# A change to a kernel

A Trainium2 kernel in Tile for eight cores. Each change is traced through the code before it is run; then its result is given, and at the end why.

## The inputs

From the reference program:

~~~python
D_MODEL = 1024
BATCH = 1
SEQ = 1024
DEPTH = 2
GRID_W = 64
CTX_LEN = 256
HEAD_DIM = 64
BLOCK = 128
WINDOW = 128
ATTN_SCALE = HEAD_DIM ** -0.5
ROPE_THETA = 10000.0
AXIS_FREQS = HEAD_DIM // 4
A_HEADS = 4
A_KV_HEADS = 2
B_HEADS = 4
B_KV_HEADS = 2
C_HEADS = 8
C_HEAD_DIM = 64
C_INNER = C_HEADS * C_HEAD_DIM
C_GROUPS = 2
C_STATE = 128
C_CONV = 5
C_CHUNK = 128
C_CONV_CH = C_INNER + 2 * C_GROUPS * C_STATE
MIX_WIDTH = (A_HEADS + B_HEADS) * HEAD_DIM + C_INNER
PROJ_SIZES = (A_HEADS * HEAD_DIM, A_KV_HEADS * HEAD_DIM, A_KV_HEADS * HEAD_DIM,
              B_HEADS * HEAD_DIM, B_KV_HEADS * HEAD_DIM, B_KV_HEADS * HEAD_DIM,
              C_INNER, C_CONV_CH, 2 * C_HEADS)
IN_COLS = sum(PROJ_SIZES)
D_FF = -(-8 * D_MODEL // (3 * 256)) * 256
DEEPNORM_ALPHA = (2 * DEPTH) ** 0.25
DEEPNORM_BETA = (8 * DEPTH) ** -0.25
LN_EPS = 1e-5
RMS_EPS = 1e-6
F32 = jnp.float32
kernel_name = 'hybrid_hymba_dit_prefix_block'
_drawn_inputs = setup_float32
def setup_float32(seed: int = 0) -> dict:
    key = jax.random.key(0)
    ks = jax.random.split(key, 23)
    nrm = lambda k, shape, scale: jax.random.normal(k, shape, F32) * scale
    dt0 = jnp.exp(jax.random.uniform(ks[13], (DEPTH, 2, C_HEADS), F32, math.log(1e-3), math.log(1e-1)))
    return {
        'x': nrm(ks[0], (BATCH, SEQ, D_MODEL), 1.0),
        'c': nrm(ks[1], (BATCH, D_MODEL), 1.0),
        'ctx': nrm(ks[2], (BATCH, CTX_LEN, D_MODEL), 1.0),
        'c_ctx': nrm(ks[3], (D_MODEL,), 1.0),
        'w_ada': nrm(ks[4], (DEPTH, D_MODEL, 6 * D_MODEL), 0.5 * D_MODEL ** -0.5),
        'b_ada': nrm(ks[5], (DEPTH, 6 * D_MODEL), 0.01),
        'w_in': nrm(ks[6], (DEPTH, D_MODEL, IN_COLS), D_MODEL ** -0.5),
        'sink': nrm(ks[7], (DEPTH, A_HEADS), 0.5),
        'q_gain': 1.0 + nrm(ks[8], (DEPTH, HEAD_DIM), 0.02),
        'k_gain': 1.0 + nrm(ks[9], (DEPTH, HEAD_DIM), 0.02),
        'conv_w': nrm(ks[10], (DEPTH, C_CONV, C_CONV_CH), C_CONV ** -0.5),
        'conv_b': nrm(ks[11], (DEPTH, C_CONV_CH), 0.01),
        'a_log': jnp.log(jax.random.uniform(ks[12], (DEPTH, 2, C_HEADS), F32, 1.0, 16.0)),
        'dt_bias': dt0 + jnp.log(-jnp.expm1(-dt0)),
        'd_skip': 1.0 + nrm(ks[14], (DEPTH, C_HEADS), 0.02),
        'gnorm_w': 1.0 + nrm(ks[15], (DEPTH, C_INNER), 0.02),
        'w_out': nrm(ks[16], (DEPTH, MIX_WIDTH, D_MODEL), DEEPNORM_BETA * MIX_WIDTH ** -0.5),
        'ln1_g': 1.0 + nrm(ks[17], (DEPTH, D_MODEL), 0.02),
        'ln1_b': nrm(ks[18], (DEPTH, D_MODEL), 0.01),
        'ln2_g': 1.0 + nrm(ks[19], (DEPTH, D_MODEL), 0.02),
        'ln2_b': nrm(ks[20], (DEPTH, D_MODEL), 0.01),
        'w_gu': nrm(ks[21], (DEPTH, D_MODEL, 2 * D_FF), D_MODEL ** -0.5),
        'w_down': nrm(ks[22], (DEPTH, D_FF, D_MODEL), DEEPNORM_BETA * D_FF ** -0.5),
    }
def setup_float32(seed=0):
    import zlib
    import numpy as np
    out = dict(_drawn_inputs(seed))
    spreads = {}
    factors = {'ctx': 8.0,
     'c_ctx': 4.588,
     'b_ada': 8.0,
     'sink': 64.0,
     'q_gain': 8.0,
     'k_gain': 8.0,
     'conv_b': 8.0,
     'd_skip': 35.859,
     'gnorm_w': 30.076,
     'ln1_b': 4.07,
     'ln2_b': 4.028}
    for name, (base, spread) in spreads.items():
        noise = np.random.default_rng([zlib.crc32(name.encode()), seed]).standard_normal(out[name].shape)
        drawn = base * np.exp(spread * noise) if base else spread * noise
        out[name] = __import__('jax').numpy.asarray(drawn.astype(out[name].dtype))
    for name, factor in factors.items():
        out[name] = (out[name] * factor).astype(out[name].dtype)
    return out
def setup_inputs():
    return {k: jnp.asarray(v).astype(jnp.bfloat16) for k, v in setup_float32(0).items()}
~~~

## The kernel

This version passes the check below. Parts that the changes do not touch are left out, as marked.

~~~python
import numpy as np
import ml_dtypes
import concourse.bass as bass
import concourse.tile as tile
from concourse import mybir
BF = mybir.dt.bfloat16
F32 = mybir.dt.float32
F16 = mybir.dt.float16
ACT = mybir.ActivationFunctionType
OP = mybir.AluOpType
AX = mybir.AxisListType
ALL = ("core_a", "core_b", "hbm")
GROUPS = [list(range(8))]
D = 1024
KT = 8
NX = 128
NC = 32
NT = NX + NC
FF = 2816
NFF = FF // 128
ALPHA = 4.0 ** 0.25
NEG = -30000.0
PAY = 644
SEND = 264
XW = 168
CW = 164
C0 = 132
def input_shard_spec():
    return {
        "x": (None, ALL, None),
        "ctx": (None, ALL, None),
        "c": (None, ALL),
        "c_ctx": (ALL,),
        "w_ada": (None, ALL, None),
    }
# ... lines 36 to 75 left out
def kernel(tc, ins, outs):
# ... lines 77 to 81 left out
    t_f16 = nc.inline_tensor(f16np, name="cst_f16")
    t_bf = nc.inline_tensor(bfnp, name="cst_bf")
    t_core = nc.inline_tensor(corenp, name="cst_core")
    t_edge = nc.inline_tensor(edgenp, name="cst_edge")
    pid = nc.partition_id()
    with ExitStack() as st:
        cp = st.enter_context(tc.sbuf_pool(name="const", bufs=1))
# ... lines 89 to 92 left out
        def bank(name, shape, dt=F32):
            return pp.tile(shape, dt, name=name, tag="a")
        def bank2(name, shape, dt=F32):
            return pq.tile(shape, dt, name=name, tag="s")
        SHARE = {"PT1": "ffT", "bk2": "ax", "hs2": "snd", "hs4": "snd",
                 "lnsq": "mixT", "lnxn": "uT", "xjk": "jk", "cjk": "jk", "xn_in": "xgf", "cn_in": "cgf",
                 "cdd0": "cdd", "cdd1": "cdd", "cto0": "cxde0", "cto1": "cxde1", "xto0": "xxde0", "xto1": "xxde1",
                 "qksq": "xgn", "lnm2": "qkrs", "m1": "lnvar", "fo0": "xgm0", "fo1": "xgm1", "rT": "xp"}
        def S(name, shape, dt=F16, bufs=None):
            tag = SHARE.get(name, name)
            if bufs is None:
                return sp.tile(shape, dt, name=name, tag=tag)
            return sp.tile(shape, dt, name=name, tag=tag, bufs=bufs)
        V, SC, PE, GP, SP = nc.vector, nc.scalar, nc.tensor, nc.gpsimd, nc.sync
        phase = {"pre": None, "ops": []}
        NOSYNC = mybir.DependencyInfo(mybir.DependencyClass.NoSync, mybir.DependencyReason.DATA)
        def act_phase(which):
            p = SC.preload_act_table(ACT.Silu) if which == "silu" else \
                SC.preload_act_table_set("natural_log_exp_and_others")
            for o in phase["ops"]:
                tc.add_manual_dep(p.ins, o.ins.name, NOSYNC, reason="phase")
            phase["pre"], phase["ops"] = p, []
        def TA(*a, **k):
            o = SC.activation(*a, **k)
            if phase["pre"] is not None:
                tc.add_manual_dep(o.ins, phase["pre"].ins.name, NOSYNC, reason="phase")
            phase["ops"].append(o)
            return o
        craw = cp.tile([128, 2], BF, name="craw")
        SC.dma_start(out=craw[:, 0:1], in_=ins["c"].rearrange("o k -> k o"))
        SC.dma_start(out=craw[:, 1:2], in_=ins["c_ctx"].rearrange("(k o) -> k o", o=1))
# ... lines 124 to 126 left out
        def wtile(name):
            return wp.tile([128, 4096], BF, name=name, tag="w")
        ada0 = wtile("ada0")
        SP.dma_start(out=ada0[:, 0:2048], in_=ins["w_ada"][0, :, 0:2048])
        cbf = cp.tile([128, 384], BF, name="cbf")
        SP.dma_start(out=cbf[:], in_=t_bf[:, :])
        stc = cp.tile([96, 128], BF, name="stc")
        SP.dma_start(out=stc[:], in_=ins["b_ada"].rearrange("l (j p) -> (l j) p", p=128))
        SP.dma_start(out=xin[:], in_=ins["x"][0])
        SP.dma_start(out=cin[:], in_=ins["ctx"][0])
        cf = cp.tile([128, 1024], F16, name="cf")
        ccore = cp.tile([128, 768], F16, name="ccore")
        cedge = cp.tile([128, 2], F32, name="cedge")
        IDB, BLK, MEANB = cbf[:, 0:128], cbf[:, 128:256], cbf[:, 256:384]
        ID, GT, LT, LE, GE, ONES, MEAN, PERM = (cf[:, k * 128:(k + 1) * 128] for k in range(8))
        COS, SIN, MLQ, MRQ, MLT, MRT = (ccore[:, k * 128:(k + 1) * 128] for k in range(6))
        sta = cp.tile([96, 128], BF, name="sta")
        stb = cp.tile([96, 128], BF, name="stb")
        bcr = cp.tile([128, 88], BF, name="bcr")
        def load_conv_params():
            for i, nm in enumerate(("conv_b", "ln1_g", "ln1_b", "ln2_g", "ln2_b", "gnorm_w")):
                n = 8 if nm == "gnorm_w" else 16
                SP.dma_start(out=sta[16 * i:16 * i + n, :], in_=ins[nm].rearrange("l (j p) -> (l j) p", p=128))
            SP.dma_start(out=stb[0:80, :], in_=ins["conv_w"].rearrange("l k (j p) -> (l k j) p", p=128))
            for i, nm in enumerate(("q_gain", "k_gain")):
                for hh in range(2):
                    SP.dma_start(out=stb[80 + 2 * i:82 + 2 * i, hh * 64:hh * 64 + 64], in_=ins[nm][:, :])
        def load_bcast():
            SP.dma_start(out=bcr[:, 0:8], in_=ins["sink"].rearrange("l h -> (l h)").partition_broadcast(128))
            SP.dma_start(out=bcr[:, 8:24], in_=ins["d_skip"].rearrange("l h -> (l h)").partition_broadcast(128))
            SP.dma_start(out=bcr[:, 24:56], in_=ins["a_log"].rearrange("l d h -> (l d h)").partition_broadcast(128))
            SP.dma_start(out=bcr[:, 56:88], in_=ins["dt_bias"].rearrange("l d h -> (l d h)").partition_broadcast(128))
        def load_in(l):
            w = ins["w_in"][l].rearrange("(o p) c -> p o c", p=128)
            def ld(name, parts):
                t = wtile(name)
                v = t[:].rearrange("p (o c) -> p o c", o=KT)
                for (dst, src, n) in parts:
                    SP.dma_start(out=v[:, :, dst:dst + n], in_=w[:, :, src:src + n])
                return v
            dtw = cp.tile([128, KT, 16], BF, name=f"dtw{l}")
            x0 = ld(f"win_x0_{l}", [(0, 1536, 512)])
            if l == 0:
                SP.dma_start(out=cf[:], in_=t_f16[:, :])
            x1 = ld(f"win_x1_{l}", [(0, 2048, 512)])
            if l == 0:
                load_conv_params()
            SP.dma_start(out=dtw[:], in_=w[:, :, 2560:2576])
            kv = ld(f"win_kv_{l}", [(0, 256, 256), (256, 768, 256)])
            if l == 0:
                SP.dma_start(out=ccore[:], in_=t_core[bass.ds(pid, 1), :, :].rearrange("o p f -> (o p) f"))
                SP.dma_start(out=cedge[:], in_=t_edge[bass.ds(pid, 1), :, :].rearrange("o p f -> (o p) f"))
                load_bcast()
            z = ld(f"win_z_{l}", [(0, 1024, 512)])
            qn = ld(f"win_q_{l}", [(0, 0, 256), (256, 512, 256)])
            return (x0, x1, kv, z, qn), dtw
        def load_out(l):
            w = ins["w_out"][l].rearrange("(o p) c -> p o c", p=128)
            r = []
            for i in range(2):
                t = wtile(f"wout{l}_{i}")
                SP.dma_start(out=t[:].rearrange("p (o c) -> p o c", o=4), in_=w[:, 4 * i:4 * i + 4, :])
                r.append(t[:].rearrange("p (o c) -> p o c", o=4))
            return r
        def load_gu(l, i):
            w = ins["w_gu"][l].rearrange("(o p) c -> p o c", p=128)
            t = wtile(f"wgu{l}_{i}")
            v = t[:].rearrange("p (o g c) -> p o g c", o=KT, g=2)
            for g in range(2):
                SP.dma_start(out=v[:, :, g, :], in_=w[:, :, g * FF + i * 256:g * FF + (i + 1) * 256])
            return v
        def load_dn(l, i):
            w = ins["w_down"][l].rearrange("(o p) c -> p o c", p=128)
            t = wtile(f"wdn{l}_{i}")
            n = min(4, NFF - 4 * i)
            v = t[:].rearrange("p (o c) -> p o c", o=4)
            SP.dma_start(out=v[:, 0:n, :], in_=w[:, 4 * i:4 * i + n, :])
            return v
        w_in0 = load_in(0)
        eps_ln = cp.tile([128, 1], F32, name="eps_ln")
        V.memset(eps_ln[:], 1e-5)
        eps_rms = cp.tile([128, 1], F32, name="eps_rms")
        V.memset(eps_rms[:], 1e-6)
        one_c = cp.tile([128, 1], F32, name="one_c")
        V.memset(one_c[:], 1.0)
        csl = cp.tile([128, 2], F16, name="csl")
        TA(csl[:], craw[:], ACT.Silu)
        modv = [cp.tile([128, 48, 2], F32, name=f"modv{l}") for l in range(2)]
        def ada_matmuls(ps, wt, wcol, j0, n):
            for j in range(n):
                PE.matmul(ps[:, (j0 + j) * 2:(j0 + j) * 2 + 2], wt[:, wcol + j * 128:wcol + (j + 1) * 128], csl[:],
                          start=True, stop=True)
        def gather(dst, src, name):
            with tc.collective(replica_groups=GROUPS, shared_outs=[dst[:]], sems=1) as cc:
                (recv,) = cc.sems
                inc = cc.remote_dma_broadcast_einops(dst[:], src, remote_sem=recv, repeat="R p f -> S p R f")
                cc.wait_inc(recv, inc, acquire=[dst[:]])
        def alltoall(dst, src, name):
            with tc.collective(replica_groups=GROUPS, shared_outs=[dst[:]], sems=1) as cc:
                (recv,) = cc.sems
                inc = cc.remote_dma_broadcast_einops(dst[:], src, remote_sem=recv, rearrange="R P S F -> S P R F")
                cc.wait_inc(recv, inc, acquire=[dst[:]])
        psm = bank("psm", [128, 96])
        ada_matmuls(psm, ada0, 0, 0, 16)
        m0 = cp.tile([128, 32], F32, name="m0")
        V.tensor_copy(m0[:], psm[:, 0:32])
        mg0 = cp.tile([128, 8, 32], F32, name="mg0")
        gather(mg0, m0[:], "mod0")
        pcols = cp.tile([128, 272], F32, name="pcols")
# ... lines 236 to 247 left out
        def PC(nm, l, i=0, n=1):
            base = {"cb": l * 8, "g1": 16 + l * 8, "b1": 32 + l * 8, "g2": 48 + l * 8, "b2": 64 + l * 8, "gn": 80 + l * 4,
                    "cw": 88 + l * 40, "qg": 168 + l, "kg": 170 + l, "ba": 172 + l * 48}[nm]
            return pcols[:, base + i:base + i + n]
        def finish_mod(l, j0, j1, gathered):
            n = j1 - j0
            sl = modv[l][:, j0:j1, :]
            V.tensor_reduce(sl.rearrange("p j w -> p (j w)"), gathered.rearrange("p r f -> p f r"), axis=AX.X, op=OP.add)
            V.tensor_tensor(sl, sl, PC("ba", l, j0, n).unsqueeze(2).to_broadcast([128, n, 2]), OP.add)
        finish_mod(0, 0, 16, mg0[:])
# ... lines 258 to 263 left out
        ppa = bank("ppa", [128, 176], BF)
        PE.transpose(ppa[:, 0:88], sta[0:88, :], IDB[0:88, 0:88])
        PE.transpose(ppa[:, 88:172], stb[0:84, :], IDB[0:84, 0:84])
        V.tensor_copy(pcols[:, 0:172], ppa[:, 0:172])
        bcf = cp.tile([128, 88], F32, name="bcf")
        V.tensor_copy(bcf[:], bcr[:])
        aneg_ = cp.tile([128, 32], F32, name="aneg")
        sinkf = [bcf[:, l * 4:l * 4 + 4] for l in range(2)]
        dskip = [bcf[:, 8 + l * 8:16 + l * 8] for l in range(2)]
        aneg = [aneg_[:, l * 16:l * 16 + 16] for l in range(2)]
        dtb = [bcf[:, 56 + l * 16:72 + l * 16] for l in range(2)]
        sinkc = cp.tile([128, 1], F32, name="sinkc")
        for h in range(4):
            V.tensor_copy(sinkc[32 * h:32 * h + 32, :], sinkf[0][32 * h:32 * h + 32, h:h + 1])
        pay = cp.tile([128, PAY], F16, name="pay")
        GP.memset(pay[:], 1.0)
        cvn = cp.tile([128, 2, 4, 65], F16, name="cvn")
        GP.memset(cvn[:], 1.0)
        upx = [cp.tile([128, 4, 128], F16, name=f"upx{b}") for b in range(2)]
        upc = [cp.tile([128, 4, NC], F16, name=f"upc{b}") for b in range(2)]
        aoc2 = [cp.tile([128, 2, 64], F16, name=f"aoc{b}") for b in range(2)]
        for b in range(2):
            GP.memset(upx[b][:], 0.0)
            GP.memset(upc[b][:], 0.0)
            GP.memset(aoc2[b][:], 0.0)
        def layer_norm_T(rT, nt, og, ob, xout, hout, modl):
            sq = S("lnsq", [128, KT, NT], BF)
            stp = bank("lnst", [128, 2, nt])
# ... lines 292 to 331 left out
        def fold_mod(name, l_ln, og, ob, l_mod, jsc, jsh):
            g = cp.tile([128, KT, 2], F32, name=name + "g")
            b = cp.tile([128, KT, 2], F32, name=name + "b")
            sc = modv[l_mod][:, jsc:jsc + 8, :]
            V.tensor_tensor(g[:], sc, PC(og, l_ln, 0, 8).unsqueeze(2).to_broadcast([128, KT, 2]), OP.mult)
            V.tensor_tensor(b[:], sc, PC(ob, l_ln, 0, 8).unsqueeze(2).to_broadcast([128, KT, 2]), OP.mult)
            V.tensor_tensor(b[:], b[:], modv[l_mod][:, jsh:jsh + 8, :], OP.add)
            return g, b
        def make_dg(l):
            dg = S("dg", [128, 5, KT, 128], BF)
            for k in range(KT):
                for tp in range(5):
                    V.tensor_scalar(dg[:, tp, k, :], IDB, PC("cw", l, tp * 8 + k), None, OP.mult)
            return dg
# ... lines 346 to 348 left out
        dg = make_dg(0)
        for l in range(2):
            last = l == 1
            nq = NX if last else NT
            (wx0, wx1, wkv, wz, wqn), wdt = w_in0 if l == 0 else load_in(l)
            if l == 0:
                ada1 = wtile("ada1")
                SP.dma_start(out=ada1[:], in_=ins["w_ada"][0, :, 2048:6144])
                ada2 = wtile("ada2")
                SP.dma_start(out=ada2[:], in_=ins["w_ada"][1, :, 0:4096])
                ada3 = wtile("ada3")
                SP.dma_start(out=ada3[:, 0:2048], in_=ins["w_ada"][1, :, 4096:6144])
            wo = load_out(l)
# ... lines 362 to 380 left out
            psv = bank("psv", [128, 272])
# ... lines 382 to 436 left out
            wq = wtile(f"wqp{l}")[:].rearrange("p (o c) -> p o c", o=KT)
# ... lines 438 to 490 left out
                def bcast(ap):
                    return ap.unsqueeze(2).to_broadcast([P, 8, 64])
# ... lines 493 to 508 left out
            def rms_rs(sq, nn, shape, tag):
                pms = bank("pms", shape)
                PE.matmul(pms[:], BLK, sq, start=True, stop=True)
                rs = S(tag, shape, F32)
                TA(rs[:], pms[:], ACT.Ln, bias=eps_rms[:])
                TA(rs[:], rs[:], ACT.Exp, scale=-0.5)
                return rs
# ... lines 516 to 527 left out
            qrs = rms_rs(qsq[:, :, 0:nq], nq, [128, 2, nq], "qkrs")
# ... lines 529 to 531 left out
            for br in range(2):
# ... lines 533 to 538 left out
                for g in range(2):
                    pr = slice(64 * g, 64 * g + 64)
                    V.tensor_tensor(upx[br][pr, 2 * g:2 * g + 2, :], qt1[pr], qt2[pr], OP.add)
                    if not last:
                        GP.tensor_copy(upc[br][pr, 2 * g:2 * g + 2, :], uq[pr, br, :, NX:NT])
            nk = 2 if last else 4
            bk = S(f"bk{nk}", [128, 8, nk * 64], BF)
            cst = bk if nk == 4 else S("bk4", [128, 8, 256], BF)
            seqs = [[("c", i) for i in range(8)] + [("x", i) for i in range(8)],
                    [("c", 7 - i) for i in range(8)] + [("x", 7 - i) for i in range(8)]]
            def slot(s, dr):
                kind, i = s
                if kind == "c":
                    return cst[:, i, (2 + dr) * 64:(3 + dr) * 64]
                return bk[:, i, dr * 64:(dr + 1) * 64]
            for dr in range(2):
                GP.memset(slot(seqs[dr][0], dr), 0.0)
            for s_ in range(15):
                for dr in range(2):
                    a, b = seqs[dr][s_], seqs[dr][s_ + 1]
                    kf = (2 if a[0] == "c" else 0) + dr
                    V.scalar_tensor_tensor(slot(b, dr), slot(a, dr), rvf[:, a[1], 128 + kf:129 + kf],
                                           rv[:, a[1], kf * 64:(kf + 1) * 64], OP.mult, OP.add)
            hs = S(f"hs{nk}", [128, 8, nk * 64], BF)
            alltoall(hs, bk[:], f"hs{l}")
            def ssd_diag(P, c0, r, tagp):
                dtaf = r["dtaf"]
                psg = bank("psg", [P, 2, P])
                for g in range(2):
                    PE.matmul(psg[:, g, :], uT[:, 4 + g, c0:c0 + P], uT[:, 6 + g, c0:c0 + P], start=True, stop=True)
                Ms, xds = [], []
                for dr, msk, lhs in ((0, LE, GT), (1, GE, LT)):
                    xd = S(tagp + f"xd{dr}", [P, 8, 64], F16)
                    GP.tensor_tensor(xd[:], r["xs3"], r["dt"][:, dr * 8:dr * 8 + 8].unsqueeze(2).to_broadcast([P, 8, 64]),
                                     OP.mult)
                    xds.append(xd)
                    gm = S(tagp + f"gm{dr}", [P, 2, P], BF)
                    V.tensor_tensor(gm[:], psg[:], msk[0:P, 0:P].unsqueeze(1).to_broadcast([P, 2, P]), OP.mult)
                    dd = S(tagp + f"dd{dr}", [P, 8, P], F16)
                    for h in range(8):
                        GP.tensor_scalar(dd[:, h, :], msk[0:P, 0:P], dtaf[:, dr * 8 + h:dr * 8 + h + 1], None, OP.mult)
                    E = S(tagp + f"E{dr}", [P, 8, P], BF)
                    step = 4 if P == 128 else 8
                    for h0 in range(0, 8, step):
                        ps = bank("pseg", [P, step, P])
                        PE.matmul(ps[:], lhs[0:P, 0:P], dd[:, h0:h0 + step, :], start=True, stop=True)
                        TA(E[:, h0:h0 + step, :], ps[:], ACT.Exp)
                    for g in range(2):
                        V.tensor_tensor(E[:, 4 * g:4 * g + 4, :], E[:, 4 * g:4 * g + 4, :],
                                        gm[:, g, :].unsqueeze(1).to_broadcast([P, 4, P]), OP.mult)
                    Ms.append(E)
                t3 = S(tagp + "t3", [P, 8, 64], BF)
                GP.tensor_tensor(t3[:], r["xs3"], dskip[l][0:P, :].unsqueeze(2).to_broadcast([P, 8, 64]), OP.mult)
                r["Ms"], r["t3"], r["xd"] = Ms, t3, xds
            def ssd_out(P, c0, r, hs, kf, tagp, szt, mixT, m0):
                ee = r["ee"]
                ts = [r["t3"]]
                for dr in range(2):
                    po = bank("poff", [P, 8, 64])
                    for g in range(2):
                        PE.matmul(po[:, 4 * g:4 * g + 4, :], uT[:, 6 + g, c0:c0 + P],
                                  hs[:, 4 * g:4 * g + 4, (kf + dr) * 64:(kf + dr) * 64 + 64], start=True, stop=True)
                    t = S(tagp + f"to{dr}", [P, 8, 64], BF)
                    V.tensor_tensor(t[:], po[:], ee[:, 16 + dr * 8:24 + dr * 8].unsqueeze(2).to_broadcast([P, 8, 64]), OP.mult)
                    ts.append(t)
                py = bank("py", [P, 8, 64])
                PE.matmul(py[:], ID[0:P, 0:P], ts[0][:], start=True, stop=False)
                for h in range(8):
                    for dr in range(2):
                        PE.matmul(py[:, h, :], r["Ms"][dr][:, h, :], r["xd"][dr][:, h, :], start=False, stop=False)
                PE.matmul(py[:], ID[0:P, 0:P], ts[1][:], start=False, stop=False)
                PE.matmul(py[:], ID[0:P, 0:P], ts[2][:], start=False, stop=True)
                g_ = S(tagp + "gf", [P, 512], F32)
                V.tensor_tensor(g_[:], py[:].rearrange("p h d -> p (h d)"), szt[:], OP.mult)
                ms = S(tagp + "ms", [P, 2], F32)
                jk = S(tagp + "jk", [P, 512], BF)
                for g in range(2):
                    SC.activation(jk[:, g * 256:g * 256 + 256], g_[:, g * 256:g * 256 + 256], ACT.Square,
                                  accum_out=ms[:, g:g + 1])
                TA(ms[:], ms[:], ACT.Ln, scale=1.0 / 256.0, bias=eps_rms[0:P, :])
                TA(ms[:], ms[:], ACT.Exp, scale=-0.5)
                gn = S(tagp + "gn", [P, 512], F16)
                for g in range(2):
                    V.tensor_scalar(gn[:, g * 256:g * 256 + 256], g_[:, g * 256:g * 256 + 256], ms[:, g:g + 1], None, OP.mult)
                pt = bank("ptg", [128, 4, P], F16)
                for i in range(4):
                    PE.transpose(pt[:, i, :], gn[:, i * 128:(i + 1) * 128], ID[0:P, 0:P])
                for i in range(4):
                    if i % 2:
                        SC.mul(mixT[:, 4 + i, m0:m0 + P], pt[:, i, :], PC("gn", l, i))
                    else:
                        V.tensor_scalar(mixT[:, 4 + i, m0:m0 + P], pt[:, i, :], PC("gn", l, i), None, OP.mult)
            mixT = S("mixT", [128, KT, NT], F16)
# ... lines 632 to 644 left out
            for br in range(2):
                nxt = 3 if br == 0 else 8
                def kx(t):
                    if br == 0:
                        return own[:, 0:128] if t == 1 else kw[:, 0 if t == 0 else 1, 0:128]
                    return kvg[:, t, 258:386]
                def vx(g, t):
                    if br == 0:
                        if t == 1:
                            return own[:, 128 + 65 * g:193 + 65 * g]
                        return kw[:, 0 if t == 0 else 1, 128 + 65 * g:193 + 65 * g]
                    return kvg[:, t, 386 + 65 * g:451 + 65 * g]
# ... lines 657 to 688 left out
                PT = S(f"PT{br}", [128, nxt + 2, 4, 128], F16)
# ... lines 690 to 757 left out
            ssd_diag(128, 0, rx, "x")
            if not last:
                ssd_diag(NC, C0, rc, "c")
# ... lines 761 to 763 left out
            if l == 0:
                psm1 = bank("psm", [128, 96])
                ada_matmuls(psm1, ada1, 0, 0, 32)
                psm2 = bank("psm", [128, 96])
                ada_matmuls(psm2, ada2, 0, 0, 32)
                ada_matmuls(psm2, ada3, 0, 32, 16)
                m1 = cp.tile([128, 160], F32, name="m1")
                V.tensor_copy(m1[:, 0:64], psm1[:, 0:64])
                V.tensor_copy(m1[:, 64:160], psm2[:])
                mg1 = wtile("mg1")[:, 0:2560].bitcast(F32).rearrange("p (r f) -> p r f", r=8)
# ... lines 774 to 781 left out
                foldA["in1"] = fold_mod("in1", 0, "g2", "b2", 1, 8, 0)
            def residual(rT, ps, mts, gate_j, xres, nt):
                for i, mt in enumerate(mts):
                    V.scalar_tensor_tensor(rT[:, mt, 0:NX], ps[:, i, 0:NX], modv[l][:, gate_j + mt, 0:1],
                                           xres[:, mt, 0:NX], OP.mult, OP.add)
                    if nt > NX:
                        V.scalar_tensor_tensor(rT[:, mt, NX:NT], ps[:, i, NX:NT], modv[l][:, gate_j + mt, 1:2],
                                               xres[:, mt, NX:NT], OP.mult, OP.add)
# ... lines 790 to 804 left out
            for i in range(11):
                wg = load_gu(l, i)
# ... lines 807 to 820 left out
            wd = [load_dn(l, i) for i in range(6)]
# ... lines 822 to 830 left out
            if not last:
                xT = S("xres", [128, KT, NT], F16, bufs=2)
# ... lines 833 to 848 left out
~~~

## The check

Each version is built for the chip and then run in the instruction-level simulator with its race detector on. The run must end, and the outputs must be finite and agree with the reference within bounds. A version can fail by a data race, a semaphore race, a deadlock, NaN or inf, wrong values, a read of memory that it has not written, or a refusal by the build. The simulator fills memory that was never written with NaN and refuses most reads of bytes that still belong to an earlier tile. Tile gives a tile its slot at its first write; tiles of one tag take their slots in the order in which the code first writes them, while other ready work may be reordered; a deadlock over slots is found when the kernel is built.

## Change 1, to the kernel above

~~~diff
--- before.py
+++ after.py
@@ -97,7 +97,7 @@
         SHARE = {"PT1": "ffT", "bk2": "ax", "hs2": "snd", "hs4": "snd",
                  "lnsq": "mixT", "lnxn": "uT", "xjk": "jk", "cjk": "jk", "xn_in": "xgf", "cn_in": "cgf",
                  "cdd0": "cdd", "cdd1": "cdd", "cto0": "cxde0", "cto1": "cxde1", "xto0": "xxde0", "xto1": "xxde1",
-                 "qksq": "xgn", "lnm2": "qkrs", "m1": "lnvar", "fo0": "xgm0", "fo1": "xgm1", "rT": "xp"}
+                 "qksq": "xgn", "lnm2": "qkrs", "wqp": "ffT", "mg1": "PT0", "m1": "lnvar", "fo0": "xgm0", "fo1": "xgm1", "rT": "xp"}
         def S(name, shape, dt=F16, bufs=None):
             tag = SHARE.get(name, name)
             if bufs is None:
@@ -142,67 +142,89 @@
         COS, SIN, MLQ, MRQ, MLT, MRT = (ccore[:, k * 128:(k + 1) * 128] for k in range(6))
         sta = cp.tile([96, 128], BF, name="sta")
         stb = cp.tile([96, 128], BF, name="stb")
+        stg4 = cp.tile([4, 128], BF, name="stg4")
         bcr = cp.tile([128, 88], BF, name="bcr")
-        def load_conv_params():
-            for i, nm in enumerate(("conv_b", "ln1_g", "ln1_b", "ln2_g", "ln2_b", "gnorm_w")):
-                n = 8 if nm == "gnorm_w" else 16
-                SP.dma_start(out=sta[16 * i:16 * i + n, :], in_=ins[nm].rearrange("l (j p) -> (l j) p", p=128))
-            SP.dma_start(out=stb[0:80, :], in_=ins["conv_w"].rearrange("l k (j p) -> (l k j) p", p=128))
+        for i, nm in enumerate(("conv_b", "ln1_g", "ln1_b", "ln2_g", "ln2_b", "gnorm_w")):
+            n = 8 if nm == "gnorm_w" else 16
+            SC.dma_start(out=sta[16 * i:16 * i + n, :], in_=ins[nm].rearrange("l (j p) -> (l j) p", p=128))
+        SC.dma_start(out=stb[0:80, :], in_=ins["conv_w"].rearrange("l k (j p) -> (l k j) p", p=128))
+        SYNC = mybir.DependencyInfo(mybir.DependencyClass.Sync, mybir.DependencyReason.DATA)
+        chain = {"prev": None, "gate": None}
+        def LD(out_, in_):
+            d = SP.dma_start(out=out_, in_=in_)
+            if chain["prev"] is not None:
+                tc.add_manual_dep(d.ins, chain["prev"].ins.name, NOSYNC, reason="stream")
+            if chain["gate"] is not None:
+                tc.add_manual_dep(d.ins, chain["gate"].ins.name, SYNC, reason="gate")
+                chain["gate"] = None
+            chain["prev"] = d
+        W = {}
+        def l_win(l, nm, parts):
+            def f():
+                w = ins["w_in"][l].rearrange("(o p) c -> p o c", p=128)
+                v = wtile(f"win_{nm}_{l}")[:].rearrange("p (o c) -> p o c", o=KT)
+                for (dst, src, n) in parts:
+                    LD(v[:, :, dst:dst + n], w[:, :, src:src + n])
+                W[nm, l] = v
+            return f
+        def l_dt(l):
+            def f():
+                t = cp.tile([128, KT, 16], BF, name=f"dtw{l}")
+                LD(t[:], ins["w_in"][l].rearrange("(o p) c -> p o c", p=128)[:, :, 2560:2576])
+                W["dt", l] = t
+            return f
+        def l_ada(nm, l, c0, n):
+            def f():
+                t = wtile(nm)
+                LD(t[:, 0:n], ins["w_ada"][l, :, c0:c0 + n])
+                W[nm] = t
+            return f
+        def l_out(l, i):
+            def f():
+                w = ins["w_out"][l].rearrange("(o p) c -> p o c", p=128)
+                v = wtile(f"wout{l}_{i}")[:].rearrange("p (o c) -> p o c", o=4)
+                LD(v, w[:, 4 * i:4 * i + 4, :])
+                W["out", l, i] = v
+            return f
+        def l_gu(l, i):
+            def f():
+                w = ins["w_gu"][l].rearrange("(o p) c -> p o c", p=128)
+                v = wtile(f"wgu{l}_{i}")[:].rearrange("p (o g c) -> p o g c", o=KT, g=2)
+                for g in range(2):
+                    LD(v[:, :, g, :], w[:, :, g * FF + i * 256:g * FF + (i + 1) * 256])
+                W["gu", l, i] = v
+            return f
+        def l_dn(l, i):
+            def f():
+                w = ins["w_down"][l].rearrange("(o p) c -> p o c", p=128)
+                n = min(4, NFF - 4 * i)
+                v = wtile(f"wdn{l}_{i}")[:].rearrange("p (o c) -> p o c", o=4)
+                LD(v[:, 0:n, :], w[:, 4 * i:4 * i + n, :])
+                W["dn", l, i] = v
+            return f
+        def l_gains():
             for i, nm in enumerate(("q_gain", "k_gain")):
                 for hh in range(2):
-                    SP.dma_start(out=stb[80 + 2 * i:82 + 2 * i, hh * 64:hh * 64 + 64], in_=ins[nm][:, :])
-        def load_bcast():
-            SP.dma_start(out=bcr[:, 0:8], in_=ins["sink"].rearrange("l h -> (l h)").partition_broadcast(128))
-            SP.dma_start(out=bcr[:, 8:24], in_=ins["d_skip"].rearrange("l h -> (l h)").partition_broadcast(128))
-            SP.dma_start(out=bcr[:, 24:56], in_=ins["a_log"].rearrange("l d h -> (l d h)").partition_broadcast(128))
-            SP.dma_start(out=bcr[:, 56:88], in_=ins["dt_bias"].rearrange("l d h -> (l d h)").partition_broadcast(128))
-        def load_in(l):
-            w = ins["w_in"][l].rearrange("(o p) c -> p o c", p=128)
-            def ld(name, parts):
-                t = wtile(name)
-                v = t[:].rearrange("p (o c) -> p o c", o=KT)
-                for (dst, src, n) in parts:
-                    SP.dma_start(out=v[:, :, dst:dst + n], in_=w[:, :, src:src + n])
-                return v
-            dtw = cp.tile([128, KT, 16], BF, name=f"dtw{l}")
-            x0 = ld(f"win_x0_{l}", [(0, 1536, 512)])
-            if l == 0:
-                SP.dma_start(out=cf[:], in_=t_f16[:, :])
-            x1 = ld(f"win_x1_{l}", [(0, 2048, 512)])
-            if l == 0:
-                load_conv_params()
-            SP.dma_start(out=dtw[:], in_=w[:, :, 2560:2576])
-            kv = ld(f"win_kv_{l}", [(0, 256, 256), (256, 768, 256)])
-            if l == 0:
-                SP.dma_start(out=ccore[:], in_=t_core[bass.ds(pid, 1), :, :].rearrange("o p f -> (o p) f"))
-                SP.dma_start(out=cedge[:], in_=t_edge[bass.ds(pid, 1), :, :].rearrange("o p f -> (o p) f"))
-                load_bcast()
-            z = ld(f"win_z_{l}", [(0, 1024, 512)])
-            qn = ld(f"win_q_{l}", [(0, 0, 256), (256, 512, 256)])
-            return (x0, x1, kv, z, qn), dtw
-        def load_out(l):
-            w = ins["w_out"][l].rearrange("(o p) c -> p o c", p=128)
-            r = []
-            for i in range(2):
-                t = wtile(f"wout{l}_{i}")
-                SP.dma_start(out=t[:].rearrange("p (o c) -> p o c", o=4), in_=w[:, 4 * i:4 * i + 4, :])
-                r.append(t[:].rearrange("p (o c) -> p o c", o=4))
-            return r
-        def load_gu(l, i):
-            w = ins["w_gu"][l].rearrange("(o p) c -> p o c", p=128)
-            t = wtile(f"wgu{l}_{i}")
-            v = t[:].rearrange("p (o g c) -> p o g c", o=KT, g=2)
-            for g in range(2):
-                SP.dma_start(out=v[:, :, g, :], in_=w[:, :, g * FF + i * 256:g * FF + (i + 1) * 256])
-            return v
-        def load_dn(l, i):
-            w = ins["w_down"][l].rearrange("(o p) c -> p o c", p=128)
-            t = wtile(f"wdn{l}_{i}")
-            n = min(4, NFF - 4 * i)
-            v = t[:].rearrange("p (o c) -> p o c", o=4)
-            SP.dma_start(out=v[:, 0:n, :], in_=w[:, 4 * i:4 * i + n, :])
-            return v
-        w_in0 = load_in(0)
+                    LD(stg4[2 * i:2 * i + 2, hh * 64:hh * 64 + 64], ins[nm][:, :])
+        def l_bcast():
+            LD(bcr[:, 0:8], ins["sink"].rearrange("l h -> (l h)").partition_broadcast(128))
+            LD(bcr[:, 8:24], ins["d_skip"].rearrange("l h -> (l h)").partition_broadcast(128))
+            LD(bcr[:, 24:56], ins["a_log"].rearrange("l d h -> (l d h)").partition_broadcast(128))
+            LD(bcr[:, 56:88], ins["dt_bias"].rearrange("l d h -> (l d h)").partition_broadcast(128))
+        def l_core():
+            LD(ccore[:], t_core[bass.ds(pid, 1), :, :].rearrange("o p f -> (o p) f"))
+            LD(cedge[:], t_edge[bass.ds(pid, 1), :, :].rearrange("o p f -> (o p) f"))
+        def l_cf():
+            LD(cf[:], t_f16[:, :])
+        def in_loads(l):
+            return {"x0": l_win(l, "x0", [(0, 1536, 512)]), "x1": l_win(l, "x1", [(0, 2048, 512)]),
+                    "kv": l_win(l, "kv", [(0, 256, 256), (256, 768, 256)]), "z": l_win(l, "z", [(0, 1024, 512)]),
+                    "q": l_win(l, "q", [(0, 0, 256), (256, 512, 256)]), "dt": l_dt(l)}
+        def pump(*fs):
+            for f in fs:
+                f()
+        IL = [in_loads(0), in_loads(1)]
+        pump(IL[0]["x0"])
         eps_ln = cp.tile([128, 1], F32, name="eps_ln")
         V.memset(eps_ln[:], 1e-5)
         eps_rms = cp.tile([128, 1], F32, name="eps_rms")
@@ -216,15 +238,22 @@
             for j in range(n):
                 PE.matmul(ps[:, (j0 + j) * 2:(j0 + j) * 2 + 2], wt[:, wcol + j * 128:wcol + (j + 1) * 128], csl[:],
                           start=True, stop=True)
+        gtile = cp.tile([1, 16], F32, name="gtile")
+        def mark():
+            g = GP.memset(gtile[0:1, 0:1], 0.0)
+            tc.keep_in_program_order(g)
+            chain["gate"] = g
         def gather(dst, src, name):
             with tc.collective(replica_groups=GROUPS, shared_outs=[dst[:]], sems=1) as cc:
                 (recv,) = cc.sems
                 inc = cc.remote_dma_broadcast_einops(dst[:], src, remote_sem=recv, repeat="R p f -> S p R f")
+                mark()
                 cc.wait_inc(recv, inc, acquire=[dst[:]])
         def alltoall(dst, src, name):
             with tc.collective(replica_groups=GROUPS, shared_outs=[dst[:]], sems=1) as cc:
                 (recv,) = cc.sems
                 inc = cc.remote_dma_broadcast_einops(dst[:], src, remote_sem=recv, rearrange="R P S F -> S P R F")
+                mark()
                 cc.wait_inc(recv, inc, acquire=[dst[:]])
         psm = bank("psm", [128, 96])
         ada_matmuls(psm, ada0, 0, 0, 16)
@@ -232,6 +261,7 @@
         V.tensor_copy(m0[:], psm[:, 0:32])
         mg0 = cp.tile([128, 8, 32], F32, name="mg0")
         gather(mg0, m0[:], "mod0")
+        pump(l_cf, IL[0]["x1"], l_gains, IL[0]["dt"], IL[0]["kv"])
         pcols = cp.tile([128, 272], F32, name="pcols")
         ppc = bank("ppc", [128, 96], BF)
         PE.transpose(ppc[:], stc[:], IDB[0:96, 0:96])
@@ -245,6 +275,10 @@
             PE.transpose(psc[:, k, :], cin[:, k * 128:(k + 1) * 128], IDB[0:NC, 0:NC])
         V.tensor_copy(xT[:, :, 0:NX], pst[:])
         SC.copy(xT[:, :, NX:NT], psc[:])
+        ppa = bank("ppa", [128, 176], BF)
+        PE.transpose(ppa[:, 0:88], sta[0:88, :], IDB[0:88, 0:88])
+        PE.transpose(ppa[:, 88:168], stb[0:80, :], IDB[0:80, 0:80])
+        V.tensor_copy(pcols[:, 0:168], ppa[:, 0:168])
         def PC(nm, l, i=0, n=1):
             base = {"cb": l * 8, "g1": 16 + l * 8, "b1": 32 + l * 8, "g2": 48 + l * 8, "b2": 64 + l * 8, "gn": 80 + l * 4,
                     "cw": 88 + l * 40, "qg": 168 + l, "kg": 170 + l, "ba": 172 + l * 48}[nm]
@@ -254,6 +288,13 @@
             sl = modv[l][:, j0:j1, :]
             V.tensor_reduce(sl.rearrange("p j w -> p (j w)"), gathered.rearrange("p r f -> p f r"), axis=AX.X, op=OP.add)
             V.tensor_tensor(sl, sl, PC("ba", l, j0, n).unsqueeze(2).to_broadcast([128, n, 2]), OP.add)
+        def make_dg(l):
+            dg = S("dg", [128, 5, KT, 128], BF)
+            for k in range(KT):
+                for tp in range(5):
+                    V.tensor_scalar(dg[:, tp, k, :], IDB, PC("cw", l, tp * 8 + k), None, OP.mult)
+            return dg
+        dg = make_dg(0)
         finish_mod(0, 0, 16, mg0[:])
         V.tensor_scalar(modv[0][:, 8:16, :], modv[0][:, 8:16, :], 1.0, None, OP.add)
         hT = S("hT", [128, KT, NT], F16, bufs=2)
@@ -261,20 +302,6 @@
             V.tensor_scalar(hT[:, k, 0:NX], xT[:, k, 0:NX], modv[0][:, 8 + k, 0:1], modv[0][:, k, 0:1], OP.mult, OP.add)
             SC.activation(hT[:, k, NX:NT], xT[:, k, NX:NT], ACT.Identity, scale=modv[0][:, 8 + k, 1:2],
                           bias=modv[0][:, k, 1:2])
-        ppa = bank("ppa", [128, 176], BF)
-        PE.transpose(ppa[:, 0:88], sta[0:88, :], IDB[0:88, 0:88])
-        PE.transpose(ppa[:, 88:172], stb[0:84, :], IDB[0:84, 0:84])
-        V.tensor_copy(pcols[:, 0:172], ppa[:, 0:172])
-        bcf = cp.tile([128, 88], F32, name="bcf")
-        V.tensor_copy(bcf[:], bcr[:])
-        aneg_ = cp.tile([128, 32], F32, name="aneg")
-        sinkf = [bcf[:, l * 4:l * 4 + 4] for l in range(2)]
-        dskip = [bcf[:, 8 + l * 8:16 + l * 8] for l in range(2)]
-        aneg = [aneg_[:, l * 16:l * 16 + 16] for l in range(2)]
-        dtb = [bcf[:, 56 + l * 16:72 + l * 16] for l in range(2)]
-        sinkc = cp.tile([128, 1], F32, name="sinkc")
-        for h in range(4):
-            V.tensor_copy(sinkc[32 * h:32 * h + 32, :], sinkf[0][32 * h:32 * h + 32, h:h + 1])
         pay = cp.tile([128, PAY], F16, name="pay")
         GP.memset(pay[:], 1.0)
         cvn = cp.tile([128, 2, 4, 65], F16, name="cvn")
@@ -337,28 +364,13 @@
             V.tensor_tensor(b[:], sc, PC(ob, l_ln, 0, 8).unsqueeze(2).to_broadcast([128, KT, 2]), OP.mult)
             V.tensor_tensor(b[:], b[:], modv[l_mod][:, jsh:jsh + 8, :], OP.add)
             return g, b
-        def make_dg(l):
-            dg = S("dg", [128, 5, KT, 128], BF)
-            for k in range(KT):
-                for tp in range(5):
-                    V.tensor_scalar(dg[:, tp, k, :], IDB, PC("cw", l, tp * 8 + k), None, OP.mult)
-            return dg
         left = (pid + 7) % 8
         right = (pid + 1) % 8
         foldA = {}
-        dg = make_dg(0)
         for l in range(2):
             last = l == 1
             nq = NX if last else NT
-            (wx0, wx1, wkv, wz, wqn), wdt = w_in0 if l == 0 else load_in(l)
-            if l == 0:
-                ada1 = wtile("ada1")
-                SP.dma_start(out=ada1[:], in_=ins["w_ada"][0, :, 2048:6144])
-                ada2 = wtile("ada2")
-                SP.dma_start(out=ada2[:], in_=ins["w_ada"][1, :, 0:4096])
-                ada3 = wtile("ada3")
-                SP.dma_start(out=ada3[:, 0:2048], in_=ins["w_ada"][1, :, 4096:6144])
-            wo = load_out(l)
+            wx0, wx1, wkv, wdt = W["x0", l], W["x1", l], W["kv", l], W["dt", l]
             xp = S("xp", [128, KT, XW], F16)
             hal = S("hal", [128, KT, 4, 2], F16)
             for grp in ((0, 3), (3, 6), (6, 8)):
@@ -378,6 +390,24 @@
             V.tensor_copy(hal[:, :, 3, :], xp[:, :, C0 + 32:C0 + 34])
             hg = S("hg", [128, 8, 64], F16)
             gather(hg, hal[:].rearrange("p a b c -> p (a b c)"), f"halo{l}")
+            if l == 0:
+                pump(l_core, l_bcast, IL[0]["z"], IL[0]["q"])
+                ppg = bank("ppg", [128, 4], BF)
+                PE.transpose(ppg[:], stg4[:], IDB[0:4, 0:4])
+                V.tensor_copy(pcols[:, 168:172], ppg[:])
+                bcf = cp.tile([128, 88], F32, name="bcf")
+                V.tensor_copy(bcf[:], bcr[:])
+                aneg_ = cp.tile([128, 32], F32, name="aneg")
+                sinkf = [bcf[:, l * 4:l * 4 + 4] for l in range(2)]
+                dskip = [bcf[:, 8 + l * 8:16 + l * 8] for l in range(2)]
+                aneg = [aneg_[:, l * 16:l * 16 + 16] for l in range(2)]
+                dtb = [bcf[:, 56 + l * 16:72 + l * 16] for l in range(2)]
+                sinkc = cp.tile([128, 1], F32, name="sinkc")
+                for h in range(4):
+                    V.tensor_copy(sinkc[32 * h:32 * h + 32, :], sinkf[0][32 * h:32 * h + 32, h:h + 1])
+            else:
+                pump(l_out(1, 0), l_out(1, 1))
+            wz, wqn = W["z", l], W["q", l]
             psv = bank("psv", [128, 272])
             for (a, b, w, c0, n) in ((256, 272, wdt, 0, 16), (0, 128, wkv, 128, 128), (128, 256, wkv, 384, 128)):
                 for k in range(KT):
@@ -434,7 +464,7 @@
                     for tp in range(5):
                         PE.matmul(ps[:, i, :], dg[:, tp, ct, :], xp[:, ct, tp:tp + CW], start=(tp == 0), stop=(tp == 4))
                     TA(uT[:, ct, :], ps[:, i, :], ACT.Silu, bias=PC("cb", l, ct))
-            wq = wtile(f"wqp{l}")[:].rearrange("p (o c) -> p o c", o=KT)
+            wq = S("wqp", [128, KT, 512], BF)
             for br in range(2):
                 V.tensor_copy(wq[:, :, br * 256:br * 256 + 256].rearrange("p o (i g d) -> p o i g d", i=2, g=2),
                               wqn[:, :, br * 256:br * 256 + 256].rearrange("p o (g i d) -> p o i g d", i=2, g=2))
@@ -506,6 +536,10 @@
             rvf = S("rv", [128, 8, SEND // 2], F32)
             alltoall(rvf, sndf[:], f"st{l}")
             rv = rvf[:].bitcast(BF)
+            if l == 0:
+                pump(l_ada("ada1", 0, 2048, 4096))
+            else:
+                pump(l_gu(1, 0))
             def rms_rs(sq, nn, shape, tag):
                 pms = bank("pms", shape)
                 PE.matmul(pms[:], BLK, sq, start=True, stop=True)
@@ -525,6 +559,10 @@
             V.tensor_copy(pay[:, 516:580].rearrange("p (b f) -> p b f", b=2), uk[:, :, NX:NT])
             kvg = S("kvg", [128, 8, PAY], F16)
             gather(kvg, pay[:], f"kv{l}")
+            if l == 0:
+                pump(l_ada("ada2", 1, 0, 4096), l_ada("ada3", 1, 4096, 2048), l_out(0, 0))
+            else:
+                pump(l_gu(1, 1), l_gu(1, 2))
             qrs = rms_rs(qsq[:, :, 0:nq], nq, [128, 2, nq], "qkrs")
             gq = S("gq8", [128, 1], F32)
             V.tensor_scalar(gq[:], PC("qg", l), 0.125, None, OP.mult)
@@ -540,27 +578,7 @@
                     pr = slice(64 * g, 64 * g + 64)
                     V.tensor_tensor(upx[br][pr, 2 * g:2 * g + 2, :], qt1[pr], qt2[pr], OP.add)
                     if not last:
-                        GP.tensor_copy(upc[br][pr, 2 * g:2 * g + 2, :], uq[pr, br, :, NX:NT])
-            nk = 2 if last else 4
-            bk = S(f"bk{nk}", [128, 8, nk * 64], BF)
-            cst = bk if nk == 4 else S("bk4", [128, 8, 256], BF)
-            seqs = [[("c", i) for i in range(8)] + [("x", i) for i in range(8)],
-                    [("c", 7 - i) for i in range(8)] + [("x", 7 - i) for i in range(8)]]
-            def slot(s, dr):
-                kind, i = s
-                if kind == "c":
-                    return cst[:, i, (2 + dr) * 64:(3 + dr) * 64]
-                return bk[:, i, dr * 64:(dr + 1) * 64]
-            for dr in range(2):
-                GP.memset(slot(seqs[dr][0], dr), 0.0)
-            for s_ in range(15):
-                for dr in range(2):
-                    a, b = seqs[dr][s_], seqs[dr][s_ + 1]
-                    kf = (2 if a[0] == "c" else 0) + dr
-                    V.scalar_tensor_tensor(slot(b, dr), slot(a, dr), rvf[:, a[1], 128 + kf:129 + kf],
-                                           rv[:, a[1], kf * 64:(kf + 1) * 64], OP.mult, OP.add)
-            hs = S(f"hs{nk}", [128, 8, nk * 64], BF)
-            alltoall(hs, bk[:], f"hs{l}")
+                        V.tensor_copy(upc[br][pr, 2 * g:2 * g + 2, :], uq[pr, br, :, NX:NT])
             def ssd_diag(P, c0, r, tagp):
                 dtaf = r["dtaf"]
                 psg = bank("psg", [P, 2, P])
@@ -569,14 +587,14 @@
                 Ms, xds = [], []
                 for dr, msk, lhs in ((0, LE, GT), (1, GE, LT)):
                     xd = S(tagp + f"xd{dr}", [P, 8, 64], F16)
-                    GP.tensor_tensor(xd[:], r["xs3"], r["dt"][:, dr * 8:dr * 8 + 8].unsqueeze(2).to_broadcast([P, 8, 64]),
+                    V.tensor_tensor(xd[:], r["xs3"], r["dt"][:, dr * 8:dr * 8 + 8].unsqueeze(2).to_broadcast([P, 8, 64]),
                                      OP.mult)
                     xds.append(xd)
                     gm = S(tagp + f"gm{dr}", [P, 2, P], BF)
                     V.tensor_tensor(gm[:], psg[:], msk[0:P, 0:P].unsqueeze(1).to_broadcast([P, 2, P]), OP.mult)
                     dd = S(tagp + f"dd{dr}", [P, 8, P], F16)
                     for h in range(8):
-                        GP.tensor_scalar(dd[:, h, :], msk[0:P, 0:P], dtaf[:, dr * 8 + h:dr * 8 + h + 1], None, OP.mult)
+                        V.tensor_scalar(dd[:, h, :], msk[0:P, 0:P], dtaf[:, dr * 8 + h:dr * 8 + h + 1], None, OP.mult)
                     E = S(tagp + f"E{dr}", [P, 8, P], BF)
                     step = 4 if P == 128 else 8
                     for h0 in range(0, 8, step):
@@ -588,7 +606,7 @@
                                         gm[:, g, :].unsqueeze(1).to_broadcast([P, 4, P]), OP.mult)
                     Ms.append(E)
                 t3 = S(tagp + "t3", [P, 8, 64], BF)
-                GP.tensor_tensor(t3[:], r["xs3"], dskip[l][0:P, :].unsqueeze(2).to_broadcast([P, 8, 64]), OP.mult)
+                V.tensor_tensor(t3[:], r["xs3"], dskip[l][0:P, :].unsqueeze(2).to_broadcast([P, 8, 64]), OP.mult)
                 r["Ms"], r["t3"], r["xd"] = Ms, t3, xds
             def ssd_out(P, c0, r, hs, kf, tagp, szt, mixT, m0):
                 ee = r["ee"]
@@ -628,6 +646,34 @@
                         SC.mul(mixT[:, 4 + i, m0:m0 + P], pt[:, i, :], PC("gn", l, i))
                     else:
                         V.tensor_scalar(mixT[:, 4 + i, m0:m0 + P], pt[:, i, :], PC("gn", l, i), None, OP.mult)
+            ssd_diag(128, 0, rx, "x")
+            if not last:
+                ssd_diag(NC, C0, rc, "c")
+            nk = 2 if last else 4
+            bk = S(f"bk{nk}", [128, 8, nk * 64], BF)
+            cst = bk if nk == 4 else S("bk4", [128, 8, 256], BF)
+            seqs = [[("c", i) for i in range(8)] + [("x", i) for i in range(8)],
+                    [("c", 7 - i) for i in range(8)] + [("x", 7 - i) for i in range(8)]]
+            def slot(s, dr):
+                kind, i = s
+                if kind == "c":
+                    return cst[:, i, (2 + dr) * 64:(3 + dr) * 64]
+                return bk[:, i, dr * 64:(dr + 1) * 64]
+            for dr in range(2):
+                GP.memset(slot(seqs[dr][0], dr), 0.0)
+            for s_ in range(15):
+                for dr in range(2):
+                    a, b = seqs[dr][s_], seqs[dr][s_ + 1]
+                    kf = (2 if a[0] == "c" else 0) + dr
+                    V.scalar_tensor_tensor(slot(b, dr), slot(a, dr), rvf[:, a[1], 128 + kf:129 + kf],
+                                           rv[:, a[1], kf * 64:(kf + 1) * 64], OP.mult, OP.add)
+            hs = S(f"hs{nk}", [128, 8, nk * 64], BF)
+            alltoall(hs, bk[:], f"hs{l}")
+            if l == 0:
+                pump(l_out(0, 1), l_gu(0, 0), l_gu(0, 1))
+            else:
+                pump(l_gu(1, 3), l_gu(1, 4))
+            wo = [W["out", l, 0], W["out", l, 1]]
             mixT = S("mixT", [128, KT, NT], F16)
             kw = S("kw", [128, 2, 258], F16)
             V.tensor_copy(kw[:, 0, :], kvg[:, bass.ds(left, 1), 0:258].rearrange("p o f -> p (o f)"))
@@ -755,22 +801,19 @@
                     hc0 = S("hc0", [128, 2, NC], F16)
                     SC.copy(hc0[:], ptc[:, :, 0, :])
                     V.tensor_tensor(mixT[:, 2 * br:2 * br + 2, NX:NT], ptc[:, :, 1, :], hc0[:], OP.add)
-            ssd_diag(128, 0, rx, "x")
-            if not last:
-                ssd_diag(NC, C0, rc, "c")
             ssd_out(128, 0, rx, hs, 0, "x", sz, mixT, 0)
             if not last:
                 ssd_out(NC, C0, rc, hs, 2, "c", szc, mixT, NX)
             if l == 0:
                 psm1 = bank("psm", [128, 96])
-                ada_matmuls(psm1, ada1, 0, 0, 32)
+                ada_matmuls(psm1, W["ada1"], 0, 0, 32)
                 psm2 = bank("psm", [128, 96])
-                ada_matmuls(psm2, ada2, 0, 0, 32)
-                ada_matmuls(psm2, ada3, 0, 32, 16)
+                ada_matmuls(psm2, W["ada2"], 0, 0, 32)
+                ada_matmuls(psm2, W["ada3"], 0, 32, 16)
                 m1 = cp.tile([128, 160], F32, name="m1")
                 V.tensor_copy(m1[:, 0:64], psm1[:, 0:64])
                 V.tensor_copy(m1[:, 64:160], psm2[:])
-                mg1 = wtile("mg1")[:, 0:2560].bitcast(F32).rearrange("p (r f) -> p r f", r=8)
+                mg1 = S("mg1", [128, 8, 160], F32)
                 gather(mg1, m1[:], "mod1")
                 finish_mod(0, 16, 48, mg1[:, :, 0:64])
                 finish_mod(1, 0, 48, mg1[:, :, 64:160])
@@ -803,7 +846,9 @@
             act_phase("silu")
             ffT = S("ffT", [128, NFF, NT], F16)
             for i in range(11):
-                wg = load_gu(l, i)
+                if ("gu", l, i) not in W:
+                    pump(l_gu(l, i))
+                wg = W["gu", l, i]
                 for j in range(2):
                     ps = bank("psgu", [128, 2, nq])
                     for gg in range(2):
@@ -818,7 +863,8 @@
             GP.tensor_scalar(ax2[:, :, 0:nq], x1[:, :, 0:nq], ALPHA, None, OP.mult)
             if not last:
                 dg = make_dg(1)
-            wd = [load_dn(l, i) for i in range(6)]
+            pump(*[l_dn(l, i) for i in range(6)])
+            wd = [W["dn", l, i] for i in range(6)]
             rT2 = S("rT", [128, KT, NT], F16)
             for mts in ((0, 1, 2), (3, 4, 5), (6, 7)):
                 ps = bank("psd", [128, len(mts), nq])
@@ -829,6 +875,7 @@
                 residual(rT2, ps, mts, 40, ax2, nq)
             og, ob = (lambda k: PC("g2", l, k)), (lambda k: PC("b2", l, k))
             if not last:
+                pump(*[IL[1][k] for k in ("x0", "x1", "dt", "kv", "z", "q")])
                 xT = S("xres", [128, KT, NT], F16, bufs=2)
                 hT = S("hT", [128, KT, NT], F16, bufs=2)
                 layer_norm_T(rT2, nq, og, ob, xT, hT, foldA["in1"])
~~~

### Trace

1. Hunks, in order.
 - SHARE: `wqp` takes tag `ffT`, `mg1` takes tag `PT0`.
 - Loads: `sta` and `stb[0:80]` load from the ACT queue. The gains go to a new `stg4` [4,128]. Every weight load becomes a closure through `LD`, chained on SP, stored in `W`.
 - `gtile`/`mark`: a GP memset inside each `gather`/`alltoall`, used as a gate for the next `LD`.
 - Setup: `pump` after mod0. `ppa` moves up and covers columns 0:168. `make_dg(0)` moves before `finish_mod`.
 - Layer: `bcf`, `sinkc` and `aneg_` move into the layer-0 body after the halo gather. `ppg` fills `pcols[:, 168:172]`.
 - `wq` leaves pool `w`. Pumps follow the halo, st, kv and hs exchanges.
 - `upc`, `xd`, `dd` and `t3` move from GP to V. `ssd_diag` moves ahead of the `bk` scan, and the scan moves after it.
 - Tail: `mg1` becomes an S tile. The gu loop loads on demand. Layer 1's input loads are pumped late in layer 0.

2. Tag `ffT`. Bytes per partition: `wqp` 8·512·2 = 8192, `PT1` 10·4·128·2 = 10240, `ffT` 22·160·2 = 7040. The maximum stays 10240. First writes per layer run wqp, PT1, ffT. Does PT1's slot wait on something that needs PT1? The readers of `wq` make the queries, which `qt1`, `qt2` and `upx` consume before attention, so wqp is released without PT1. Layer 1's wqp waits for layer 0's ffT, read by the down projection that precedes it. No cycle.

3. Tag `PT0`. `PT0` takes (3+2)·4·128·2 = 5120 bytes and `mg1` takes 8·160·4 = 5120, so there is no growth. mg1 follows attention, and `finish_mod(1, 0, 48, mg1[:, :, 64:160])` releases it before layer 1's PT0. Could another core write mg1 while PT0 is still live here? The gather declares `shared_outs=[dst[:]]`, the same form in which the S tiles `hg`, `rvf`, `kvg` and `hs` (the last on shared tag `snd`) receive remote data. The destination kind is not new.

4. Names in `W`. In layer 0, `wx0, wx1, wkv, wdt` need x0 (pumped at setup) and x1, dt, kv (pumped after mod0). `wz, wqn` are read after `pump(l_core, l_bcast, IL[0]["z"], IL[0]["q"])`. `W["out", 0, 0]` comes with the kv gather and `W["out", 0, 1]` just before `wo`. ada1, ada2 and ada3 are pumped at the st and kv exchanges, before `ada_matmuls(psm1, W["ada1"], ...)`. For layer 1, x0, x1, dt, kv, z and q are pumped in `if not last`; out at halo; gu 0, 1–2 and 3–4 later, and the loop tests `not in W` for 5 to 10. Every key is filled before it is read. The list comprehensions over `l` have their own scope, so the loop's `l` survives.

5. Parameter columns. `sta[0:88]`, 16·5+8 = 88 rows, is all written; `stb[0:80]` is written. The transposes fill `ppa` 0:88 and 88:168, and exactly 0:168 is copied. `make_dg(0)` reads columns 88 to 127 (base 88, 40 columns), inside that range. The `qg`/`kg` columns 168 to 171 come from `ppg`, whose input `stg4[0:4]` is filled by four DMAs from `l_gains`: rows 0:2 and 2:4, halves 0:64 and 64:128. `PC("qg", l)` is read after the kv gather, later in the code. The BF transposes have even counts (88, 80, 4) and start at bytes 0, 176 and 0, which meets the aligned-pair condition the Trainium skill states on its PSUM page. No accumulation shares these banks.

6. `ccore`, `cedge` and `bcr` are now written only after the halo gather. Does anything read them sooner? Printed readers of `bcr`, `sinkf` and `dskip` come later. Readers of COS, cedge and the line that fills `aneg_` are in omitted lines; in the layer body, the few omitted lines before the gather lie between the projection's `for grp` header and the last `hal` copy. They are unseen and cannot be settled further.

7. Pool `w`. The order in layer 0 is ada0, x0, x1, kv, z, q, ada1, ada2, ada3, out00, out01, gu00, gu01, gu02. The depth is omitted, so what must be live? Before, `wqp` was written while q, its source, and ada1–3 and both outs were live, which is seven tiles. Now, with seven slots, gu01 (index 12) waits for q (index 5), released by the wq copy; gu02 (13) waits for ada1, released by `psm1` matmuls that need no gu tile. The six wdn tiles fit; layer 1's x0 onward wait on tiles that the gu and down matmuls release, and those matmuls need no layer 1 load. In layer 1, x0, x1, kv, z, q, out0, out1 make seven; gu0 waits for x0. No load blocks one needed to release its own slot.

8. Gates. Could a gate close a cycle? `l_cf` waits on the memset after mod0's send; that send needs m0, from ada0 and craw, both loaded earlier. The halo send needs x0, x1 and hT, loaded before its gate. The st and kv sends need kv, z, q and dt, all pumped earlier on SP. The hs send needs `rvf`. The mod1 send needs ada1–3, pumped before hs's gate. The mod1 gate falls on gu02's first load, since gu00 and gu01 are in `W`; nothing in mod1 needs that load. The memset precedes `wait_inc`, so SP does not depend on that same exchange's arrivals through it. The dependency direction matches `act_phase`: first argument waits on the second. `gtile` is touched only by GP, and each `LD` depends on a memset by a Sync edge rather than a shared semaphore count.

9. `ssd_diag` moved. Its inputs are `uT`, `rx`, `rc`, `dskip`, LE/GT masks, all earlier in the code. Tag `xgm0` is also `fo0`'s, and the first-write order is xgm0 then fo0. xgm0's last reader is the E multiply inside `ssd_diag`, before attention, so fo0 waits on finished work; fo1 likewise. `cdd0` then `cdd1` on one tag keep their order: the pseg matmuls and Exp release cdd0. Results E, xd and t3 live longer under own tags, through attention. `psg` and `pseg` keep their own order within the function, and psg is released before attention's banks.

10. GP to V. All operands of `upc`, `xd`, `dd` and `t3` are SBUF tiles, with `dtaf[:, ...]` a [P,1] scalar; VectorE supports these forms with SBUF inputs and outputs. Instances start at matching partitions (slice `pr` on both sides, 0:P elsewhere). Values are unchanged. The scan moved intact: GP zeros the first slots, 15 steps fill the other 15 per direction, and in layer 1 `bk4` holds the context half, all 8 slots written.

11. Space. Additions are one 256-byte row tile and one 64-byte tile before padding; `w` keeps its tile size. The growth is small and the total cannot be formed.

12. Weighing. No printed line gives an unordered pair, a missing writer or a slot cycle. The riskiest new access is the remote write into `mg1` on PT0's bytes; `shared_outs=[dst[:]]` with `acquire=[dst[:]]` closes it. Residual doubt sits in `mark` inside the collective and in the omitted halo-phase lines. The forecast is that the build completes and the outputs agree.

Verdict before the run: it passes the check (chance of passing: 77 in 100).

### Result

The version passed the check.

## Why change 1 passed

A near version read memory that it had not written, or went out of bounds:

~~~text
concourse.bass_interp.WorkerFailure: Worker process crashed during simulation: 1 (exit code 1), 3 (exit code 1), 4 (exit code 1), 5 (exit code 1), 6 (exit code 1), 7 (exit code 1), 8 (exit code 1)
Worker 1 raised RuntimeError: Attempt to read data for sbuf tensor bcr_136 (id: 18) accessed memory that's uninitialized
(The other workers' errors are in this exception's `raised`, and on stderr.)
~~~

From that version to this one:

~~~diff
--- before.py
+++ after.py
@@ -303,17 +303,4 @@
             SC.activation(hT[:, k, NX:NT], xT[:, k, NX:NT], ACT.Identity, scale=modv[0][:, 8 + k, 1:2],
                           bias=modv[0][:, k, 1:2])
-        ppg = bank("ppg", [128, 4], BF)
-        PE.transpose(ppg[:], stg4[:], IDB[0:4, 0:4])
-        V.tensor_copy(pcols[:, 168:172], ppg[:])
-        bcf = cp.tile([128, 88], F32, name="bcf")
-        V.tensor_copy(bcf[:], bcr[:])
-        aneg_ = cp.tile([128, 32], F32, name="aneg")
-        sinkf = [bcf[:, l * 4:l * 4 + 4] for l in range(2)]
-        dskip = [bcf[:, 8 + l * 8:16 + l * 8] for l in range(2)]
-        aneg = [aneg_[:, l * 16:l * 16 + 16] for l in range(2)]
-        dtb = [bcf[:, 56 + l * 16:72 + l * 16] for l in range(2)]
-        sinkc = cp.tile([128, 1], F32, name="sinkc")
-        for h in range(4):
-            V.tensor_copy(sinkc[32 * h:32 * h + 32, :], sinkf[0][32 * h:32 * h + 32, h:h + 1])
         pay = cp.tile([128, PAY], F16, name="pay")
         GP.memset(pay[:], 1.0)
@@ -406,4 +393,17 @@
             if l == 0:
                 pump(l_core, l_bcast, IL[0]["z"], IL[0]["q"])
+                ppg = bank("ppg", [128, 4], BF)
+                PE.transpose(ppg[:], stg4[:], IDB[0:4, 0:4])
+                V.tensor_copy(pcols[:, 168:172], ppg[:])
+                bcf = cp.tile([128, 88], F32, name="bcf")
+                V.tensor_copy(bcf[:], bcr[:])
+                aneg_ = cp.tile([128, 32], F32, name="aneg")
+                sinkf = [bcf[:, l * 4:l * 4 + 4] for l in range(2)]
+                dskip = [bcf[:, 8 + l * 8:16 + l * 8] for l in range(2)]
+                aneg = [aneg_[:, l * 16:l * 16 + 16] for l in range(2)]
+                dtb = [bcf[:, 56 + l * 16:72 + l * 16] for l in range(2)]
+                sinkc = cp.tile([128, 1], F32, name="sinkc")
+                for h in range(4):
+                    V.tensor_copy(sinkc[32 * h:32 * h + 32, :], sinkf[0][32 * h:32 * h + 32, h:h + 1])
             else:
                 pump(l_out(1, 0), l_out(1, 1))
~~~

The risk in this change is the move of the parameter loads: `bcr` and `stg4` are now written by closures that run only where `pump` calls them, so each reader must stand after its pump. `l_gains` is pumped after the mod0 gather. `l_bcast` runs only in `pump(l_core, l_bcast, IL[0]["z"], IL[0]["q"])`, after the halo gather of layer 0. `V.tensor_copy(bcf[:], bcr[:])` stands below that line in the same branch, so Tile records the four DMAs, columns 0:8, 8:24, 24:56 and 56:88, as earlier writers, and the copy waits for all 88 columns.

The near version held the same `bcf` block before the layer loop, above that pump. No write of `bcr` had yet been traced, so the copy had nothing to wait for. The message says so: `sbuf tensor bcr_136` was read uninitialized. The `ppg` lines moved with the block, but their `stg4` was already pumped after mod0, so they were not the fault. In the kernel before the change, `load_in(0)` called `load_bcast()` before the copy, which protected it there.

The rule comes from the code and the message: a dependency follows traced program order, so a load called later cannot feed an earlier read.

On a chip. No chip run of this version is shown, and a pass in the simulator leaves that open.

The trace in hindsight. The forecast was right. Step 6 decided it, asking whether anything reads `bcr` before the halo gather, though it never quoted the `bcf` copy beneath the pump. Step 1 placed that move in the layer-0 body. False: step 1, "Every weight load becomes a closure through `LD`"; `ada0` is still loaded by a plain `SP.dma_start` outside the chain. False: step 8, "each `LD` depends on a memset by a Sync edge"; `LD` sets `chain["gate"] = None` after use, so only the first load after each `mark` has that edge, and the rest have only the NoSync chain. False: step 9, that Exp helps release cdd0; only the pseg matmuls read `dd`, and Exp reads the bank. Step 7's seven tiles are `wqp`, q, three ada and two outs. That count is a floor for the depth of pool `w`; the exact depth is an assumption, the pool line being left out. Step 6 leaned on omitted lines; the pass settles them for this run, along with the doubt about `mark` inside the collective. Step 3's remote write into the shared tag also ran clean.

To carry over. When loads become closures that a later call runs, find for each loaded tile the call that runs its closure and check that every read of the tile stands below it in traced order.
